# A change to a kernel

A Trainium2 kernel in raw Bass. Each change is traced through the code before it is run; then its result is given, and at the end why.

## The inputs

From the reference program:

~~~python
D_MODEL = 1024
BATCH = 1
SEQ = 256
DEPTH = 2
D_PLE = 256
HEAD_DIM = 64
FOX_WIDTH = D_MODEL // 2
FOX_HEADS = FOX_WIDTH // HEAD_DIM
HGRN_WIDTH = D_MODEL // 2
HGRN_HEADS = HGRN_WIDTH // HEAD_DIM
HGRN_KEY_DIM = HEAD_DIM
HGRN_VAL_DIM = HEAD_DIM
D_MIX = FOX_WIDTH + HGRN_WIDTH
IN_SPLIT_SIZES = (FOX_WIDTH, FOX_WIDTH, FOX_WIDTH, FOX_HEADS, HGRN_WIDTH, HGRN_WIDTH, HGRN_WIDTH, HGRN_WIDTH)
D_IN = sum(IN_SPLIT_SIZES)
IN_SPLIT_IDX = tuple(int(v) for v in np.cumsum(IN_SPLIT_SIZES)[:-1])
Q_BLOCK = 128
CHUNK = 64
D_FF = 2816
N_EXPERTS = 8
TOP_K = 2
D_EXPERT = 3584
N_DENSE = (DEPTH + 1) // 2
N_MOE = DEPTH // 2
EPS = 1e-6
kernel_name = "hybrid_fox_hgrn2_moe_ple_trunk"
_drawn_inputs = setup_inputs
def setup_inputs(seed: int = 0) -> dict:
    key = jax.random.key(seed)
    ks = jax.random.split(key, 21)
    def nrm(k, shape, scale):
        return jax.random.normal(k, shape, jnp.float32) * scale
    def gain(k, shape):
        return 1.0 + nrm(k, shape, 0.02)
    return {
        'x': nrm(ks[0], (BATCH, SEQ, D_MODEL), 1.0),
        'p': nrm(ks[1], (DEPTH, BATCH, SEQ, D_PLE), 1.0),
        'w_in': nrm(ks[2], (DEPTH, D_MODEL, D_IN), D_MODEL ** -0.5),
        'fox_gate_bias': 2.0 + nrm(ks[3], (DEPTH, FOX_HEADS), 0.5),
        'fox_out_gain': gain(ks[4], (DEPTH, FOX_WIDTH)),
        'hgrn_lb_logits': nrm(ks[5], (DEPTH, HGRN_WIDTH), 0.1),
        'hgrn_out_gain': gain(ks[6], (DEPTH, HGRN_WIDTH)),
        'w_out': nrm(ks[7], (DEPTH, D_MIX, D_MODEL), D_MIX ** -0.5),
        'mix_norm_gain': gain(ks[8], (DEPTH, D_MODEL)),
        'ffn_norm_gain': gain(ks[9], (DEPTH, D_MODEL)),
        'ple_norm_gain': gain(ks[10], (DEPTH, D_MODEL)),
        'w_ffn_gate': nrm(ks[11], (N_DENSE, D_MODEL, D_FF), D_MODEL ** -0.5),
        'w_ffn_up': nrm(ks[12], (N_DENSE, D_MODEL, D_FF), D_MODEL ** -0.5),
        'w_ffn_down': nrm(ks[13], (N_DENSE, D_FF, D_MODEL), D_FF ** -0.5),
        'w_router': nrm(ks[14], (N_MOE, D_MODEL, N_EXPERTS), D_MODEL ** -0.5),
        'w_exp_gate': nrm(ks[15], (N_MOE, N_EXPERTS, D_MODEL, D_EXPERT), D_MODEL ** -0.5),
        'w_exp_up': nrm(ks[16], (N_MOE, N_EXPERTS, D_MODEL, D_EXPERT), D_MODEL ** -0.5),
        'w_exp_down': nrm(ks[17], (N_MOE, N_EXPERTS, D_EXPERT, D_MODEL), D_EXPERT ** -0.5),
        'w_ple': nrm(ks[18], (DEPTH, D_PLE, D_MODEL), D_PLE ** -0.5),
        'w_ple_gate': nrm(ks[19], (DEPTH, D_MODEL, D_MODEL), D_MODEL ** -0.5),
        'final_norm_gain': gain(ks[20], (D_MODEL,)),
    }
def setup_inputs(seed=0):
    import zlib
    import numpy as np
    out = dict(_drawn_inputs(seed))
    spreads = {}
    factors = {'hgrn_out_gain': 4.846,
     'ple_norm_gain': 40.115,
     'final_norm_gain': 25.621,
     'ffn_norm_gain': 2.877,
     'fox_out_gain': 2.723}
    for name, (base, spread) in spreads.items():
        noise = np.random.default_rng([zlib.crc32(name.encode()), seed]).standard_normal(out[name].shape)
        drawn = base * np.exp(spread * noise) if base else spread * noise
        out[name] = __import__('jax').numpy.asarray(drawn.astype(out[name].dtype))
    for name, factor in factors.items():
        out[name] = (out[name] * factor).astype(out[name].dtype)
    return out
~~~

## The kernel

This version passes the check below. Parts that the changes do not touch are left out, as marked.

~~~python
from contextlib import ExitStack
import concourse.bass as bass
from concourse import mybir
P = 128
DEPTH = 2
SEQ = 256
TT = SEQ // P
D = 1024
KT = D // P
DPLE = 256
PKT = DPLE // P
HD = 64
NH = 8
W = NH * HD
NP = NH // 2
# ... lines 16 to 19 left out
NC = 512
HALF = KT // 2
# ... lines 22 to 27 left out
CAP = 96
MORE = (SEQ - 1) // CAP
OVER = (2 * SEQ) // (CAP + 1)
# ... lines 31 to 34 left out
LEVELS = [1, 2, 4, 8, 16, 32, 64]
NL = len(LEVELS) + 1
STEPS = len(LEVELS) + 3
# ... lines 38 to 42 left out
U32 = mybir.dt.uint32
# ... lines 44 to 51 left out
ROW_HGRN = ROW_FOX + DEPTH * NP
ROW_LB = ROW_HGRN + DEPTH * NP
# ... lines 54 to 82 left out
NSTATIC = len(STATIC)
TAIL = ple_chunks(1)
TURN_NORM = [0, 2, 3, 4, 6, 7]
TURN_MIX = [1, 5]
MOE_NORM = 4
def split_before(turn):
# ... lines 89 to 94 stand in the diff
    return STATIC.index(key) + 1
def trunk(nc, x, p, w_in, fox_gate_bias, fox_out_gain, hgrn_lb_logits, hgrn_out_gain, w_out,
          mix_norm_gain, ffn_norm_gain, ple_norm_gain, w_ffn_gate, w_ffn_up, w_ffn_down, w_router,
          w_exp_gate, w_exp_up, w_exp_down, w_ple, w_ple_gate, final_norm_gain, out):
    ctx = ExitStack()
    with ctx:
# ... lines 101 to 112 left out
        uTh = sb("uTh", [P, KT, SEQ], F32R)
        uTl = sb("uTl", [P, KT, SEQ], F32R)
        hTr_at = (nc.sbuf_base + 31) // 32 * 32
        hTr = sb("hTr", [P, 2, TT * NC], F32R)
# ... lines 117 to 119 left out
        scores = sb("scores", [P, TT, NH, P])
# ... lines 121 to 123 left out
        masks = sb("masks", [P, NL, P])
        causal = sb("causal", [P, P])
        before = sb("before", [P, P])
# ... lines 127 to 134 left out
        lb = sb("lb", [P, DEPTH, NP])
        oml = sb("oml", [P, DEPTH, NP])
# ... lines 137 to 154 left out
        qT = region(0, NP, SEQ)
        kT = region(1024, NP, SEQ)
        fv = region(2048, TT, W)
        hqT = region(3072, NP, SEQ)
# ... lines 159 to 161 left out
        keyT = region(7168, NP, SEQ)
        spans, span_at = {}, 8192
        for m in LEVELS[1:]:
            spans[m] = region(span_at, NP * SEQ // m)
            span_at += NP * SEQ // m
        fT = region(9216, NP, SEQ)
        spans[1] = region(9216, NP * SEQ)
        qP = region(11264, NP, SEQ)
# ... lines 170 to 176 left out
        ffT = [hTr[:, i, :].rearrange("p (t c n) -> p t c n", t=TT, c=4) for i in range(2)]
# ... lines 178 to 184 left out
        exs = [region(512 * i, NC)[0:CAP, :] for i in range(2)]
        exh = [region(1024 + 512 * i, NC)[0:CAP, :] for i in range(2)]
        sel = region(2048, TT, P)
        xg = region(4096, D)
        ysb = region(5120, D)
        back = [region(6144, 2, D), region(10240, 2, D)]
# ... lines 191 to 198 stand in the diff
        def bank(b, *shape):
            if len(shape) == 2:
                return psum[b][:, 0:shape[0] * shape[1]].rearrange("p (a b) -> p a b", a=shape[0])
            return psum[b][:, :]
        at = [0]
# ... lines 204 to 215 left out
        lba, lbb, lbc = stat(2 * NP), stat(2 * NP), stat(NP)
        logit, top, topf = stat(2 * NE), stat(2 * NE), stat(2 * NE)
        topi = small[:, at[0]:at[0] + 2 * NE].bitcast(U32)
# ... lines 219 to 228 left out
        get_row, put_row = (small[:, at[0] + k:at[0] + k + 1].bitcast(U32) for k in range(2))
# ... lines 230 to 294 left out
        sel_ready, row_ps, get_ready, put_ready, xT_ps, euh_ready, eul_ready = (sem(n) for n in (
            "sel_ready", "row_ps", "get_ready", "put_ready", "xT_ps", "euh_ready", "eul_ready"))
        exsil, exh_ready, exT_ps, exT_hi, exT_ready = (sem(n) for n in ("exsil", "exh_ready", "exT_ps", "exT_hi", "exT_ready"))
# ... lines 298 to 302 left out
        def source(key):
            kind, l, c, hf = key
# ... lines 305 to 378 left out
        def _(pool):
# ... lines 380 to 393 left out
            nc.gpsimd.memset(scores[:, :, :, :], 0.0).then_inc(zeroed, 1)
# ... lines 395 to 409 left out
            nc.gpsimd.affine_select(out=pick[:, :, :], in_=pick[:, :, :], compare_op=ALU.not_equal, fill=1.0,
                                    base=-HD, pattern=[[-1, NH], [0, P]], channel_multiplier=1).then_inc(consts, 1)
# ... lines 412 to 414 left out
            for i, m in enumerate(LEVELS):
                nb = P // (2 * m)
                v = masks[:, i, :].rearrange("p (b u m) -> p b u m", u=2, m=m)[:, :, 1, :]
                nc.gpsimd.affine_select(out=v, in_=v, compare_op=ALU.is_ge, fill=1.0, base=-m,
                                        pattern=[[-2 * m, nb], [0, m]], channel_multiplier=1).then_inc(consts, 1)
                built += 1
                pool.wait_ge(consts, built)
                nc.gpsimd.affine_select(out=v, in_=v, compare_op=ALU.is_ge, fill=0.0, base=0,
                                        pattern=[[-2 * m, nb], [0, m]], channel_multiplier=1).then_inc(consts, 1)
                built += 1
            assert built == CONSTS
            def fetch(i, turns):
# ... lines 427 to 429 left out
                nc.gpsimd.indirect_dma_start(xg[0:CAP, :], None, tok, bass.IndirectOffsetOnAxis(ap=get_row[0:CAP, :], axis=0)).then_inc(xg_in, 16)
# ... lines 431 to 445 left out
            with pool.Fori(0, last_item) as i:
# ... lines 447 to 451 left out
                nc.gpsimd.indirect_dma_start(ybuf, bass.IndirectOffsetOnAxis(ap=put_row[0:CAP, :], axis=0), ysb[0:CAP, :], None).then_inc(scattered, 16)
            fetch(n_items, n_items * 2)
        @block.scalar
        def _(act):
# ... lines 456 to 459 left out
            for r0, g in ((ROW_FOX, fox_out_gain), (ROW_HGRN, hgrn_out_gain), (ROW_LB, hgrn_lb_logits)):
                act.dma_start(rows[r0:r0 + DEPTH * NP, :], g.rearrange("l (k p) -> (l k) p", p=P)).then_inc(vec_in, 16)
# ... lines 462 to 473 left out
            def hi_upto(m):
                while ahead[0] <= min(m, NSTATIC - 1):
# ... lines 476 to 479 left out
                    nc.scalar.activation(whi[:, n % SPLIT, :], raw[:, n % RAW, :], ACT.Copy).then_inc(hi_a, 1)
                    ahead[0] += 1
            def hi(n, i):
# ... lines 483 to 485 left out
                nc.scalar.activation(whi[:, s % SPLIT, :], raw[:, s % RAW, :], ACT.Copy).then_inc(hi_a, 1)
            def hi_parts(turn, t):
                for q in range(2):
                    act.wait_ge(tmp_ready, 4 * turn + 2 * t + q + 1)
                    s = slice(t * P, (t + 1) * P)
                    nc.scalar.activation(uTh[:, 4 * q:4 * q + 4, s], uT[:, 4 * q:4 * q + 4, s], ACT.Copy).then_inc(uh_ready, 1)
            def unit_exp(l, u):
# ... lines 493 to 495 left out
                t, par, heads = UNITS[u]
# ... lines 497 to 501 left out
            def pT_out(l, u):
                act.wait_ge(pT_psum[l], u + 1)
                nc.scalar.activation(probsT[u], bank(SBANK[u], 4, P), ACT.Copy).then_inc(pT_ready[l], 1)
            def head_square(l, j, b, ready, count):
                act.wait_ge(ready, count)
                nc.scalar.activation(sq[:, j % 2, :], bank(b), ACT.Square, scale=HD ** -0.5).then_inc(hsq[l], 1)
# ... lines 508 to 513 left out
            def head_hi(l, j):
                half, t = 1 - j // 2, j % 2
                act.wait_ge(tmp_ready, 4 * TURN_MIX[l] + j + 1)
                s = (slice(None), slice(4 * half, 4 * half + 4), slice(t * P, (t + 1) * P))
                nc.scalar.activation(uTh[s], uT[s], ACT.Copy).then_inc(uh_ready, 1)
            def mixer(l):
                first = STATIC.index(("in", l, "hg", 0))
                def out_of(to, b, func, scale, ready, count):
                    act.wait_ge(ready, count)
                    nc.scalar.activation(to, b, func, scale=scale).then_inc(proj_a[l], 1)
# ... lines 524 to 529 left out
                for c in range(2):
# ... lines 531 to 533 left out
                    nc.scalar.activation(keyT[:, 2 * c:2 * c + 2, :], b, ACT.Sigmoid, scale=-1.0).then_inc(proj_a[l], 1)
# ... lines 535 to 544 left out
                if l == 0:
                    act.wait_ge(consts, CONSTS)
                    nc.scalar.activation(pickr[:, :, :], pick[:, :, :], ACT.Copy)
                act.wait_ge(negc_ready[l], 1)
                nc.scalar.activation(negr[:, 0, :], negc[:, :], ACT.Copy).then_inc(negh_ready[l], 1)
                for j, (to, scale) in enumerate(((hqT, 1.0), (qT, HD ** -0.5), (kT, 1.0))):
                    for c in range(2):
                        u = 5 + 2 * j + c
                        out_of(to[:, 2 * c:2 * c + 2, :], bank(u % 4, 2, SEQ), ACT.Copy, scale, consumed, first + u)
                        hi_upto(first + u + (4 if j == 0 and c == 0 else 5))
                for par in range(2):
                    act.wait_ge(lev[l], 2 * (STEPS - 1) + par + 1)
                    nc.scalar.activation(cross[:, par::2, :], bank(step_bank(STEPS - 1) + par, NP, P), ACT.Copy).then_inc(cross_ready[l], 1)
                hi_upto(first + 16)
                out_of(hv[:, 0, :], bank(3), ACT.Copy, 1.0, tile0_in[l], 2)
                unit_exp(l, 0)
                unit_exp(l, 1)
                out_of(hv[:, 1, :], bank(0), ACT.Copy, 1.0, consumed, first + 12)
# ... lines 563 to 570 left out
                out_of(fv[:, 0, :], bank(1), ACT.Copy, 1.0, tile0_in[l], 3)
# ... lines 572 to 577 left out
                out_of(fv[:, 1, :], bank(2), ACT.Copy, 1.0, consumed, first + 14)
# ... lines 579 to 582 left out
                if l == 1:
                    act.dma_start(gainrow, ffn_norm_gain[1].rearrange("(a d) -> a d", a=1).to_broadcast([P, D])).then_inc(gainrow_in, 16)
# ... lines 585 to 596 left out
                head_hi(l, 3)
            def p_hi(l):
                act.wait_ge(pT_ps[l], 1)
                nc.scalar.activation(pT[0][:, :, :], bank(P_BANK[l], PKT, SEQ), ACT.Copy).then_inc(pT_hi[l], 1)
            def gate(l, t, n, *ready):
                act.wait_ge(*ready)
# ... lines 603 to 609 stand in the diff
                norm(0, t)
            for t in range(TT):
                hi_upto(t)
                hi_parts(TURN_NORM[0], t)
            hi_upto(2)
            mixer(0)
# ... lines 616 to 639 left out
            def hidden_hi(r):
                nt = 2 * ff_halves(r)
                hi_upto(done(("fg", 0, r + 1, 0) if r + 1 < FFR else ("fu", 0, r, ff_halves(r) - 1)) + 1)
                for t in range(TT):
                    act.wait_ge(ffT_ps, 2 * r + t + 1)
                    nc.scalar.activation(ffT[0][:, t, 0:nt, :], bank(2 + t, 4, P)[:, 0:nt, :], ACT.Copy).then_inc(ffT_hi, 1)
# ... lines 646 to 651 left out
            for t in range(TT):
                act.wait_ge(ffT_ps, 2 * (FFR - 1) + t + 1)
                nc.scalar.activation(lastT[0][:, t, :, :], bank(2 + t, 4, P)[:, 0:2, :], ACT.Copy).then_inc(ffT_hi, 1)
# ... lines 655 to 675 left out
            hi_upto(pe0 + 6)
            gate(0, 1, 1, consumed, pe0 + 5)
            nc.scalar.preload_act_table(ACT.Sqrt)
            act.wait_ge(h_ready[3], 4)
            norm(3, 1)
            hi_parts(TURN_NORM[3], 1)
# ... lines 682 to 688 stand in the diff
                    s = slice(t * P, (t + 1) * P)
                    nc.scalar.activation(uTh[:, 4 * q:4 * q + 4, s], bank(4 + 2 * t + q, 4, P), ACT.Copy).then_inc(uh_ready, 1)
            def y_out(i):
                act.wait_ge(consumed, i * EXP_LOADS + (NSTATIC + EXP_LOADS))
                act.wait_ge(scattered, i * 16 + 16)
                for q in range(2):
                    nc.scalar.activation(ysb[0:CAP, q * NC:(q + 1) * NC], bank(5 + q)[0:CAP, :], ACT.Copy).then_inc(y_ready, 1)
# ... lines 696 to 707 left out
            act.dma_start(gainrow, ple_norm_gain[1].rearrange("(a d) -> a d", a=1).to_broadcast([P, D])).then_inc(gainrow_in, 16)
            act.dma_start(fgain, final_norm_gain.rearrange("(a d) -> a d", a=1).to_broadcast([P, D])).then_inc(fgain_in, 16)
# ... lines 710 to 712 left out
            for q in range(2):
                nc.scalar.activation(ysb[:, q * NC:(q + 1) * NC], ident[:, :].unsqueeze(1).to_broadcast([P, 4, P]), ACT.Copy).then_inc(y_ready, 1)
# ... lines 715 to 719 left out
            def item(i, ahead):
                for n, (kind, r, hf) in enumerate(EXP_ORDER):
                    if kind == "g" and hf == 0 and r >= 1:
                        turn_hi(i, r - 1)
                    if kind == "g" and hf == 1:
                        act.wait_ge(consumed, i * EXP_LOADS + (NSTATIC + n + 1))
                        nc.scalar.activation(exs[r % 2], bank(r % 2)[0:CAP, :], ACT.Silu).then_inc(exsil, 1)
# ... lines 727 to 774 left out
        def _(dve):
# ... lines 776 to 787 left out
            def lo_part(n):
                return V.tensor_tensor(wlo[:, n % RAW, :], raw[:, n % RAW, :], whi[:, n % SPLIT, :].bitcast(F32),
                                       ALU.subtract).then_inc(lo_ready, 1)
# ... lines 791 to 830 left out
            def gains_rest(turn, t):
                for q in range(2):
                    s = (slice(None), slice(4 * q, 4 * q + 4), slice(t * P, (t + 1) * P))
                    dve.wait_ge(uh_ready, split_before(turn) + 2 * t + q + 1)
                    V.tensor_tensor(uTl[s], uT[s], uTh[s].bitcast(F32), ALU.subtract).then_inc(uT_ready, 1)
# ... lines 836 to 838 left out
            def rows_to_get(i, b):
# ... lines 840 to 843 left out
                V.tensor_scalar(get_row[0:CAP, :], get_row[0:CAP, :], 1, None, ALU.logical_shift_right).then_inc(get_ready, 1)
            def rows_to_put(i):
# ... lines 846 to 850 left out
                V.scalar_tensor_tensor(put_row[0:CAP, :], row_sb[0:CAP, :], -2.0, unused[0:CAP, :], ALU.add, ALU.add).then_inc(put_ready, 1)
# ... lines 852 to 854 left out
            def choose_slots():
                for t in range(TT):
                    V.tensor_scalar(sel[:, t, 0:CAP], iota[:, 0:CAP], iitem[:, t:t + 1], None, ALU.is_equal).then_inc(sel_ready, 1)
# ... lines 858 to 867 left out
            def add_to_h(t, n, of, ready):
                hv_ = h[:, t, n * NC:(n + 1) * NC]
                V.tensor_tensor(hv_, of, hv_, ALU.add).then_inc(ready, 1)
# ... lines 871 to 873 left out
            def lower_bounds():
# ... lines 875 to 878 left out
                link(V.tensor_tensor(lb[:, 1, :], lbb[:, NP:2 * NP], lbc, ALU.mult))
                link(V.tensor_scalar(oml[:, :, :], lb[:, :, :], -1.0, 1.0, ALU.mult, ALU.add))
            def mixer(l):
# ... lines 882 to 884 left out
                if l == 1:
                    for m in range(NP):
                        V.tensor_scalar(fT[:, m, :], fT[:, m, :], oml[:, l, m:m + 1], lb[:, l, m:m + 1], ALU.mult, ALU.add).then_inc(dchain, 1)
                        chain[0] += 1
                    for m in range(NP):
                        V.tensor_scalar(keyT[:, m, :], keyT[:, m, :], oml[:, l, m:m + 1], None, ALU.mult).then_inc(
                            key_ready if m == NP - 1 else dchain, 1)
                        chain[0] += 0 if m == NP - 1 else 1
# ... lines 893 to 904 left out
                for m in LEVELS[:-1]:
# ... lines 906 to 908 left out
                link(V.scalar_tensor_tensor(small_fg[0], small_fg[0], 0.0, small_fg[1], ALU.min, ALU.subtract))
                link(V.tensor_tensor_scan(small_fg[1], ones[:, :], small_fg[0], 0.0, ALU.mult, ALU.add))
                V.tensor_scalar(negc[:, :], small_fg[1], -1.0, None, ALU.mult).then_inc(negc_ready[l], 1)
                def unit_max(u):
                    t, par, heads = UNITS[u]
# ... lines 914 to 916 left out
                    cm = causal[:, :].unsqueeze(1).to_broadcast([P, len(heads), P])
# ... lines 918 to 920 left out
                def decay(i):
                    m = LEVELS[i]
                    dve.wait_ge(lev[l], 2 * (i + 3))
                    pair = spans[m].rearrange("p (b u) -> p b u", u=2)
                    nb = NP * SEQ // (2 * m)
                    later, earlier = (pair[:, :, k].unsqueeze(2).to_broadcast([P, nb, m]) for k in (1, 0))
                    (_, kl), (qu, _) = halves(keyT, m), halves(qP, m)
                    V.tensor_tensor(kl, kl, later, ALU.mult).then_inc(x_ready[l], 1)
                    V.tensor_tensor(qu, qu, earlier, ALU.mult).then_inc(x_ready[l], 1)
                def take(s):
# ... lines 931 to 933 left out
                    for par in range(2):
                        dve.wait_ge(lev[l], 2 * s + par + 1)
                        if s < 2:
                            mask = masks[:, NL - 1, :].bitcast(U32).unsqueeze(1).to_broadcast([P, NP, P])
                            V.copy_predicated(scores[:, s, par::2, :], mask, bank(b + par, NP, P)).then_inc(lev_d[l], 1)
# ... lines 939 to 948 stand in the diff
                    dve.wait_ge(hsq[l], j + 1)
                    link(V.tensor_reduce(hm[:, c], sq[:, j % 2, :].rearrange("p (h d) -> p h d", d=HD), AX, ALU.add))
                    if j >= 2:
                        r = rsum[:, (j - 2) * NH:(j - 1) * NH]
                        dve.wait_ge(probs_ready[l], NH * (j - 1))
# ... lines 954 to 957 left out
                def head_norm(j):
                    half, t = 1 - j // 2, j % 2
                    c = slice(j * NH, (j + 1) * NH)
# ... lines 961 to 963 left out
                    v = un[:, t, half * W:(half + 1) * W]
                    vt = v.rearrange("p (h d) -> p h d", h=NH)
                    y = hy[:, c].unsqueeze(2).to_broadcast([P, NH, HD])
                    if half == 0:
                        V.tensor_tensor(vt, bank(FOX_BANK[t], NH, HD), y, ALU.mult).then_inc(mix_ready[l], 1)
                    else:
                        link(V.tensor_tensor(vt, bank(HGRN_BANK[t], NH, HD), y, ALU.mult))
                        V.tensor_tensor(v, v, hgate[:, t, :], ALU.mult).then_inc(mix_ready[l], 1)
                def head_part(j):
                    half, t = 1 - j // 2, j % 2
                    return slice(None), slice(4 * half, 4 * half + 4), slice(t * P, (t + 1) * P)
                def head_gained(j):
                    half, t = 1 - j // 2, j % 2
                    row = (ROW_FOX if half == 0 else ROW_HGRN) + l * NP
                    dve.wait_ge(uT_psum, 4 * TURN_MIX[l] + j + 1)
                    g = vec[:, row:row + 4].unsqueeze(2).to_broadcast([P, 4, P])
                    V.tensor_tensor(uT[head_part(j)], bank((FOX_BANK if half == 0 else HGRN_BANK)[t], 4, P), g, ALU.mult).then_inc(tmp_ready, 1)
                def head_rest(j):
                    s = head_part(j)
                    dve.wait_ge(uh_ready, split_before(TURN_MIX[l]) + j + 1)
                    V.tensor_tensor(uTl[s], uT[s], uTh[s].bitcast(F32), ALU.subtract).then_inc(uT_ready, 1)
                lo_upto(first + 9)
                dve.wait_ge(negh_ready[l], 1)
                V.tensor_tensor(negr[:, 1, :], negc[:, :], negr[:, 0, :].bitcast(F32), ALU.subtract).then_inc(negl_ready[l], 1)
# ... lines 988 to 1046 left out
            def p_lo(l):
                dve.wait_ge(pT_hi[l], 1)
                V.tensor_tensor(pT[1][:, :, :], bank(P_BANK[l], PKT, SEQ), pT[0][:, :, :].bitcast(F32), ALU.subtract).then_inc(pT_rd[l], 1)
# ... lines 1050 to 1071 left out
            V.tensor_tensor(lba[:, 0:NP], l0, lbc, ALU.subtract).then_inc(dchain, 1)
            chain[0] += 1
            V.tensor_tensor(lba[:, NP:2 * NP], l1, lbc, ALU.subtract).then_inc(lb_max, 1)
# ... lines 1075 to 1100 left out
            def hidden_lo(r):
                nt = 2 * ff_halves(r)
                lo_upto(done(("fu", 0, r, ff_halves(r) - 1)) + (2 if r + 1 < FFR else 1))
                for t in range(TT):
                    dve.wait_ge(ffT_hi, 2 * r + t + 1)
                    V.tensor_tensor(ffT[1][:, t, 0:nt, :], bank(2 + t, 4, P)[:, 0:nt, :], ffT[0][:, t, 0:nt, :].bitcast(F32),
                                    ALU.subtract).then_inc(ffT_ready, 1)
# ... lines 1108 to 1113 left out
            for t in range(TT):
                dve.wait_ge(ffT_hi, 2 * (FFR - 1) + t + 1)
                V.tensor_tensor(lastT[1][:, t, :, :], bank(2 + t, 4, P)[:, 0:2, :], lastT[0][:, t, :, :].bitcast(F32),
                                ALU.subtract).then_inc(ffT_ready, 1)
# ... lines 1118 to 1165 left out
            V.tensor_tensor(gdiff, top2[:, :, 1], top2[:, :, 0], ALU.subtract).then_inc(rdiff, 1)
            for t in range(TT):
                c = slice(t * NE, (t + 1) * NE)
# ... lines 1169 to 1177 left out
            for t in range(TT):
                V.tensor_scalar(sel[:, t, 0:CAP], iota[:, 0:CAP], table[:, t, 0:1], None, ALU.is_equal).then_inc(sel_ready, 1)
            for k in range(MORE):
                V.tensor_scalar(over[:, k * NE:(k + 1) * NE], bank(RANKS)[:, 2 * NE:3 * NE], float((k + 1) * CAP), None, ALU.is_gt).then_inc(dchain, 1)
            chain[0] += MORE
            dve.wait_ge(dchain, chain[0])
            link(V.tensor_tensor_scan(nover, ones[:, 0:MORE * NE], over, 0.0, ALU.mult, ALU.add))
# ... lines 1185 to 1193 stand in the diff
            lo(3, 0)
            def gates_known():
                dve.wait_ge(rexp, 1)
                link(V.tensor_scalar(g1, gexp, 1.0, None, ALU.add))
                link(V.reciprocal(g1, g1))
                link(V.tensor_tensor(g2, gexp, g1, ALU.mult))
            def gates_of_tile(t):
                c = slice(t * NE, (t + 1) * NE)
                link(V.tensor_scalar(table[:, 4 + t, :], oh1[:, c], g1[:, t:t + 1], None, ALU.mult))
                link(V.scalar_tensor_tensor(table[:, 4 + t, :], oh2[:, c], g2[:, t:t + 1], table[:, 4 + t, :], ALU.mult, ALU.add))
            def over_item(n):
                link(V.scalar_tensor_tensor(hot, nover, float(n + 1), over, ALU.is_equal, ALU.mult))
                link(V.tensor_reduce(above[:, n:n + 1], hot[:, NE:MORE * NE], AX, ALU.add))
                hots = hot.rearrange("p (m b) -> p m b", m=MORE).unsqueeze(1).to_broadcast([P, FIELDS, MORE, NE])
                link(V.tensor_tensor(tprod, table.unsqueeze(2).to_broadcast([P, FIELDS, MORE, NE]), hots, ALU.mult))
                link(V.tensor_reduce(items[:, :, NE + n], tprod.rearrange("p a m b -> p a (m b)"), AX, ALU.add))
            def table_piece(n):
# ... lines 1211 to 1220 left out
                elif n == OVER_AT + OVER:
                    ranks_over = items[:, 0:2, NE:ITEMS]
                    link(V.scalar_tensor_tensor(ranks_over, above.unsqueeze(1).to_broadcast([P, 2, OVER]), -float(CAP), ranks_over, ALU.mult, ALU.add))
                    link(V.tensor_scalar(ranks_over, ranks_over, -float(CAP), None, ALU.add))
                    V.tensor_copy(item_expert[:, 0:ITEMS], items[:, FIELDS - 1, 0:ITEMS]).then_inc(table_ready, 1)
            def select(i):
                V.tensor_scalar(iitem.unsqueeze(2), items[:, 0:6, bass.ds(i, 1)], 1.0, None, ALU.mult).then_inc(mchain, 1)
# ... lines 1228 to 1233 left out
            def last_slots():
                link(V.tensor_scalar(tokf[0:CAP, 1:2], tokf[0:CAP, 0:1], -float(P), None, ALU.add))
                for t in range(TT):
                    V.tensor_scalar(slot_of[0:CAP, t, :], iota[0:CAP, :], tokf[0:CAP, t:t + 1], gate_of[0:CAP, :], ALU.is_equal, ALU.mult).then_inc(slot_ready, 1)
# ... lines 1238 to 1244 left out
            def last_rest(t):
                for q in range(2):
                    s = (slice(None), slice(4 * q, 4 * q + 4), slice(t * P, (t + 1) * P))
                    dve.wait_ge(uh_ready, split_before(TURN_NORM[5]) + 2 * t + q + 1)
                    V.tensor_tensor(uTl[s], bank(4 + 2 * t + q, 4, P), uTh[s].bitcast(F32), ALU.subtract).then_inc(uT_ready, 1)
# ... lines 1250 to 1256 stand in the diff
                    if n == PUT_AT:
                        rows_to_put(i)
                    if n == SELECT_AT:
                        select(i + 1)
                    if n == SELECT_AT + 2:
                        rows_to_get(i + 1, 7)
                    if kind == "u" and hf == 1:
                        dve.wait_ge(exsil, i * EXR + (r + 1))
                        dve.wait_ge(consumed, i * EXP_LOADS + (NSTATIC + n + 1))
                        V.tensor_tensor(exh[r % 2], bank(2 + r % 2)[0:CAP, :], exs[r % 2], ALU.mult).then_inc(exh_ready, 1)
# ... lines 1267 to 1308 left out
            for j, (c0, n) in enumerate(LAST_PARTS):
                dve.wait_ge(ple_sig[1], 4 + j)
                s = slice(c0, c0 + n)
# ... lines 1312 to 1330 left out
        def _(pe):
            T = nc.tensor
# ... lines 1333 to 1340 left out
            def product(o, sth, stl, mvh, mvl, start, stop):
                T.matmul(o, sth, mvh, start=start, stop=False)
                T.matmul(o, sth, mvl, start=False, stop=False)
                return T.matmul(o, stl, mvh, start=False, stop=stop)
# ... lines 1345 to 1350 left out
            def one_tile(o, w, t, hf, nk):
                wh, wl = w
                s = slice(t * P, (t + 1) * P)
                for k in range(nk):
                    kk = hf * HALF + k
                    last = product(o, uTh[:, kk, s], uTl[:, kk, s], wh[:, k, :], wl[:, k, :], start=kk == 0, stop=kk == KT - 1)
# ... lines 1357 to 1361 left out
            def mixer(l):
# ... lines 1363 to 1373 left out
                def transposed(name, c, between=None):
                    o = bank(begin(), 2, SEQ)
                    wh, wl = arrived(("in", l, name, c))
                    for m in range(2):
                        s = slice(m * P, (m + 1) * P)
                        for k in range(KT):
                            last = product(o[:, m, :], wh[:, k, s], wl[:, k, s], uTh[:, k, :], uTl[:, k, :],
# ... lines 1381 to 1390 left out
                def forget(c0, n):
                    pe.wait_ge(wfg_in[l], 32)
                    for k in range(KT):
                        last = T.matmul(bank(2)[:, c0:c0 + n], wfg[:, k, :], uT[:, k, c0:c0 + n], start=k == 0, stop=k == KT - 1)
                    if c0 + n == SEQ:
                        last.then_inc(fgp[l], 1)
                def step(s):
# ... lines 1398 to 1404 left out
                        pe.wait_ge(lev_d[l], 2 * (s - 1))
                    if 2 <= s < STEPS - 1:
                        m = LEVELS[s - 2]
                        for t in range(TT):
                            for hp in range(NP):
                                for par in range(2):
# ... lines 1411 to 1417 stand in the diff
                    right, ts_, tt_ = (hqT, s, s) if s < 2 else (qP, 0, 1)
                    for hp in range(NP):
                        for par in range(2):
                            b = bank(b0 + par, NP, P)
                            r = slice(par * HD, (par + 1) * HD)
                            last = T.matmul(b[:, hp, :], keyT[r, hp, ts_ * P:(ts_ + 1) * P],
                                            right[r, hp, tt_ * P:(tt_ + 1) * P], start=True, stop=True)
                            if hp == NP - 1:
                                last.then_inc(lev[l], 1)
                def pair_logits(i):
# ... lines 1428 to 1440 left out
                    for j in range(len(some)):
                        both = []
                        for u in (u0, u0 + 1):
                            both.append((bank(SBANK[u])[:, j * n:(j + 1) * n], slice(UNITS[u][1] * HD, (UNITS[u][1] + 1) * HD), UNITS[u][2][j]))
                        for o, r, hd in both:
                            T.matmul(o, qT[r, hd // 2, t * P:(t + 1) * P], kT[r, hd // 2, 0:n], start=True, stop=False)
                        for o, r, hd in both:
                            if t == 0:
                                last = T.matmul(o, pickr[r, hd, :].bitcast(F32), negc[r, 0:n], start=False, stop=True)
                            else:
                                T.matmul(o, pickr[r, hd, :], negr[r, 0, 0:n], start=False, stop=False)
                                last = T.matmul(o, pickr[r, hd, :], negr[r, 1, 0:n], start=False, stop=True)
                            if j == len(some) - 1:
                                last.then_inc(logits[l], 1)
                def pair_turn(i):
                    for u in (2 * i, 2 * i + 1):
                        pe.wait_ge(probs_ready[l], sum(len(UNITS[k][2]) for k in range(u + 1)))
                        for c in range(4):
                            last = T.transpose(bank(SBANK[u], 4, P)[:, c, :], probs[u % 2][:, c * P:(c + 1) * P], ident[:, :])
                        last.then_inc(pT_psum[l], 1)
                def attend(t):
# ... lines 1462 to 1464 left out
                    for u in ((0, 1) if t == 0 else (2, 3, 4, 5)):
                        for i, hd in enumerate(UNITS[u][2]):
                            for kt in range(nk):
                                last = T.matmul(bank(FOX_BANK[t])[:, hd * HD:(hd + 1) * HD], probsT[u][:, i * nk + kt, :],
                                                fv[:, kt, hd * HD:(hd + 1) * HD], start=kt == 0, stop=kt == nk - 1)
                    last.then_inc(fox_o[l], 1)
                def recur(t):
# ... lines 1472 to 1475 left out
                    for hd in range(NH):
                        o = bank(HGRN_BANK[t])[:, hd * HD:(hd + 1) * HD]
                        if t == 1:
                            T.matmul(o, cross[:, hd, :], hv[:, 0, hd * HD:(hd + 1) * HD], start=True, stop=False)
                        last = T.matmul(o, scores[:, t, hd, :], hv[:, t, hd * HD:(hd + 1) * HD], start=t == 0, stop=True)
                    last.then_inc(hgrn_o[l], 1)
                def head_turn(j):
                    half, t = 1 - j // 2, j % 2
# ... lines 1484 to 1489 left out
                def out_part(n, hf, t):
                    pe.wait_ge(uT_ready, split_before(TURN_MIX[l]) + 2 * (1 - hf) + t + 1)
                    wh, wl = arrived(("out", l, n, hf))
                    s = slice(t * P, (t + 1) * P)
                    for k in range(HALF):
                        kk = hf * HALF + k
# ... lines 1496 to 1501 left out
                def first_tiles(b):
# ... lines 1503 to 1527 left out
                    T.transpose(bank(2)[:, 0:P], rows[:, :], ident[:, :]).then_inc(vec_T, 1)
                    pe.wait_ge(lo_ready, 2)
                    some(0, 1, uTh, wl1, stop=True).then_inc(tile0_in[l], 1)
                    some(1, 1, uTh, wl1)
                    pe.wait_ge(uT_ready, 3)
                    some(1, 0, uTl, wh0).then_inc(consumed, 1)
                    pe.wait_ge(uT_ready, 4)
                    some(1, 1, uTl, wh1, stop=True).then_inc(consumed, 1)
# ... lines 1536 to 1612 left out
            def embed(l, w, t):
                wh, wl = w
# ... lines 1615 to 1638 left out
            T.transpose(bank(0)[:, 0:GAINS], rows[0:GAINS, :], ident[0:GAINS, 0:GAINS]).then_inc(vec_T, 1)
# ... lines 1640 to 1650 left out
            def down_part(w, t, cc, c, of, start, stop):
                wh, wl = w
# ... lines 1653 to 1735 left out
            T.matmul(bank(RANKS)[:, 0:NE], before[:, :], s0, start=True, stop=True)
            warm(10)
            pe.wait_ge(sel_count, 2)
            T.matmul(bank(RANKS)[:, NE:2 * NE], before[:, :], s1, start=True, stop=False)
            T.matmul(bank(RANKS)[:, NE:2 * NE], one, s0, start=False, stop=True)
            T.matmul(bank(RANKS)[:, 2 * NE:3 * NE], one, s0, start=True, stop=False)
            T.matmul(bank(RANKS)[:, 2 * NE:3 * NE], one, s1, start=False, stop=True).then_inc(ranks, 1)
            def rows_of_item(i, b):
                pe.wait_ge(sel_ready, i * 2 + 2)
                for t in range(TT):
                    last = T.matmul(bank(b)[0:CAP, 0:2], sel[:, t, 0:CAP], iitem[:, 2 + t:5 + t:2], start=t == 0, stop=t == TT - 1)
                last.then_inc(row_ps, 1)
            def turn_tokens(i):
                pe.wait_ge(xg_in, i * 16)
                for q in range(2):
                    for c in range(4):
                        k = 4 * q + c
                        last = T.transpose(bank(TOKENS[q], 4, CAP)[:, c, :], xg[0:CAP, k * P:(k + 1) * P], ident[0:CAP, 0:CAP])
# ... lines 1754 to 1756 left out
            for q in range(2):
                for c in range(4):
                    k = 4 * q + c
                    for t in range(TT):
                        last = T.matmul(bank(TOKENS[q], 4, CAP)[:, c, :], un[:, t, k * P:(k + 1) * P], sel[:, t, 0:CAP], start=t == 0, stop=t == TT - 1)
# ... lines 1762 to 1768 left out
            with pe.Fori(0, n_items) as i:
# ... lines 1770 to 1772 left out
                def turn(r):
                    pe.wait_ge(exh_ready, i * EXR + (r + 1))
                    for c in range(4):
                        last = T.transpose(bank(4, 4, CAP)[:, c, :], exh[r % 2][:, c * P:(c + 1) * P], ident[0:CAP, 0:CAP])
                    last.then_inc(exT_ps, 1)
                pe.wait_ge(euh_ready, i * 2 + 2)
                pe.wait_ge(eul_ready, i * 2 + 2)
                for n, (kind, r, hf) in enumerate(EXP_ORDER):
                    if kind == "d":
                        if hf == 0:
                            pe.wait_ge(exT_ready, i * EXR + (r + 1))
                        if r == 0 and hf == 0:
                            pe.wait_ge(y_ready, i * 2 + 2)
                        wh, wl = chunk_in(n, 2)
                        end = n == EXP_LOADS - 1
# ... lines 1788 to 1794 stand in the diff
                            pe.wait_ge(exh_ready, i * EXR + (r - 1))
# ... lines 1796 to 1802 stand in the diff
                        turn(r - 1)
                    if n == SELECT_AT + 1:
                        rows_of_item(i + 1, 7)
                    if n == LAST_UP:
                        turn_tokens(i + 1)
                    if n == LAST_UP + 1:
# ... lines 1809 to 1812 left out
            pe.wait_ge(euh_ready, n_items * 2 + 2)
            pe.wait_ge(eul_ready, n_items * 2 + 2)
            pe.wait_ge(slot_ready, TT)
            for t in range(TT):
                for q in range(2):
                    if t == 0:
                        pe.wait_ge(y_ready, n_items * 2 + (1 + q))
                    T.matmul(bank(LAST_BANK[t][q]), slot_of[0:CAP, t, :], ysb[0:CAP, q * NC:(q + 1) * NC], start=True, stop=True).then_inc(last_y, 1)
# ... lines 1821 to 1825 left out
            for j, (c0, n) in enumerate(LAST_PARTS):
                for hf in range(2):
                    wh, wl = tail_in(3 + hf)
                    for k in range(HALF):
                        kk = hf * HALF + k
                        c = slice(c0 - NC, c0 - NC + n)
                        last = product(bank(LAST_GATE[j])[:, 0:n], uTh[:, kk, P:2 * P], uTl[:, kk, P:2 * P], wh[:, k, c], wl[:, k, c],
                                       start=kk == 0, stop=kk == KT - 1)
                last.then_inc(last_gate, 1)
UNITS = [(0, 0, [0, 2, 4, 6]), (0, 1, [1, 3, 5, 7]),
# ... lines 1836 to 1847 left out
TOKENS = [7, 3]
# ... lines 1849 to 1852 left out
CONSTS = 6 + 2 * len(LEVELS)
# ... lines 1854 to 1875 left out
~~~

## The check

Each version is built for the chip and then run in the instruction-level simulator with its race detector on. The run must end, and the outputs must be finite and agree with the reference within bounds. A version can fail by a data race, a semaphore race, a deadlock, NaN or inf, wrong values, a read of memory that it has not written, or a refusal by the build. The simulator fills memory that was never written with NaN and refuses most reads of bytes that still belong to an earlier tile.

## Change 1, to the kernel above

~~~diff
--- before.py
+++ after.py
@@ -89,6 +89,8 @@
     return 4 * turn - (4 if turn > TURN_NORM[MOE_NORM] else 0)
 def step_bank(s):
     return 6 if s % 2 == 1 else 4
+def early_keys(s):
+    return P - LEVELS[s - 2]
 def decayed_to(s):
     return 1 + 2 * (s - 2)
 def done(key):
@@ -191,8 +193,8 @@
         slot_of = region(2304, TT, P)
         zrow = region(8192, D)
         gainrow = region(8192, D)
-        uTeh, uTel = uTh[:, :, 0:CAP], uTl[:, :, 0:CAP]
-        exhT = [[hTr[:, i, r * NC:r * NC + 4 * CAP].rearrange("p (c n) -> p c n", c=4) for i in range(2)] for r in range(2)]
+        uTeh, uTel = uTh[:, :, 0:P], uTl[:, :, 0:P]
+        exhT = [[hTr[:, i, r * NC:(r + 1) * NC].rearrange("p (c n) -> p c n", c=4) for i in range(2)] for r in range(2)]
         fgain = region(9216, D)
         fout = region(1024, TT, D)
         psum = [ctx.enter_context(nc.psum_tensor(f"bank{i}", [P, NC], F32)) for i in range(8)]
@@ -603,7 +605,7 @@
                 nc.scalar.activation(sig[:, t, n * NC:(n + 1) * NC], bank(4 + 2 * t + n), ACT.Sigmoid).then_inc(ple_sig[l], 1)
             def turn_hi(i, r):
                 act.wait_ge(exT_ps, i * EXR + (r + 1))
-                nc.scalar.activation(exhT[r % 2][0], bank(4, 4, CAP), ACT.Copy).then_inc(exT_hi, 1)
+                nc.scalar.activation(exhT[r % 2][0][:, :, 0:CAP], bank(4, 4, CAP), ACT.Copy).then_inc(exT_hi, 1)
             act.wait_ge(eps_ready, 1)
             for t in range(TT):
                 act.wait_ge(x_in[t], 16)
@@ -682,7 +684,7 @@
             mixer(1)
             def tokens_hi(i, q):
                 act.wait_ge(xT_ps, i * 2 + (q + 1))
-                nc.scalar.activation(uTeh[:, 4 * q:4 * q + 4, :], bank(TOKENS[q], 4, CAP), ACT.Copy).then_inc(euh_ready, 1)
+                nc.scalar.activation(uTeh[:, 4 * q:4 * q + 4, 0:CAP], bank(TOKENS[q], 4, CAP), ACT.Copy).then_inc(euh_ready, 1)
             def last_hi(t):
                 for q in range(2):
                     act.wait_ge(uT_psum, 4 * TURN_NORM[5] + 2 * t + q + 1)
@@ -939,10 +941,11 @@
                         else:
                             m = LEVELS[s - 2]
                             nb = P // (2 * m)
-                            mask = masks[:, s - 2, :].rearrange("p (b u m) -> p b u m", u=2, m=m)[:, :, 1, :].bitcast(U32)
-                            mask = mask.unsqueeze(1).to_broadcast([P, TT * NP, nb, m])
-                            to = scores.rearrange("p t h n -> p (t h) n")[:, par::2, :].rearrange("p a (b u m) -> p a b u m", u=2, m=m)[:, :, :, 1, :]
-                            of = bank(b + par)[:, 0:TT * NP * HD].rearrange("p (a b m) -> p a b m", a=TT * NP, m=m)
+                            keys = slice(0, early_keys(s))
+                            mask = masks[keys, s - 2, :].rearrange("p (b u m) -> p b u m", u=2, m=m)[:, :, 1, :].bitcast(U32)
+                            mask = mask.unsqueeze(1).to_broadcast([early_keys(s), TT * NP, nb, m])
+                            to = scores[keys].rearrange("p t h n -> p (t h) n")[:, par::2, :].rearrange("p a (b u m) -> p a b u m", u=2, m=m)[:, :, :, 1, :]
+                            of = bank(b + par)[keys, 0:TT * NP * HD].rearrange("p (a b m) -> p a b m", a=TT * NP, m=m)
                             V.copy_predicated(to, mask, of).then_inc(lev_d[l], 1)
                 def mean_square(j):
                     c = slice(j * NH, (j + 1) * NH)
@@ -1185,9 +1188,12 @@
             for k in range(2):
                 V.tensor_scalar(item_expert[:, ITEMS + k:ITEMS + k + 1], nover[:, MORE * NE - 1:MORE * NE], float(NE - k), None, ALU.add).then_inc(count_ready, 1)
             V.tensor_copy(iitem[:, 0:4], table[:, 0:4, 0]).then_inc(first_rows, 1)
+            for r in range(2):
+                for half in range(2):
+                    V.memset(exhT[r][half][:, :, CAP:P].bitcast(F32), 0.0)
             def tokens_lo(i, q):
                 dve.wait_ge(euh_ready, i * 2 + (q + 1))
-                V.tensor_tensor(uTel[:, 4 * q:4 * q + 4, :], bank(TOKENS[q], 4, CAP), uTeh[:, 4 * q:4 * q + 4, :].bitcast(F32),
+                V.tensor_tensor(uTel[:, 4 * q:4 * q + 4, 0:CAP], bank(TOKENS[q], 4, CAP), uTeh[:, 4 * q:4 * q + 4, 0:CAP].bitcast(F32),
                                 ALU.subtract).then_inc(eul_ready, 1)
             for q in range(2):
                 tokens_lo(0, q)
@@ -1250,7 +1256,7 @@
             def item(i, ahead, between=None):
                 def turn_lo(r):
                     dve.wait_ge(exT_hi, i * EXR + (r + 1))
-                    V.tensor_tensor(exhT[r % 2][1], bank(4, 4, CAP), exhT[r % 2][0].bitcast(F32), ALU.subtract).then_inc(exT_ready, 1)
+                    V.tensor_tensor(exhT[r % 2][1][:, :, 0:CAP], bank(4, 4, CAP), exhT[r % 2][0][:, :, 0:CAP].bitcast(F32), ALU.subtract).then_inc(exT_ready, 1)
                 for n, (kind, r, hf) in enumerate(EXP_ORDER):
                     if kind == "g" and hf == 0 and r >= 1:
                         turn_lo(r - 1)
@@ -1411,7 +1417,7 @@
                                     b = bank(b0 + par, TT * NP, HD)
                                     r = slice(par * HD, (par + 1) * HD)
                                     later = qP[r, hp, t * P:(t + 1) * P].rearrange("p (b u m) -> p b u m", u=2, m=m)[:, :, 1, :]
-                                    last = T.matmul(b[:, t * NP + hp, :], keyT[r, hp, t * P:(t + 1) * P], later, start=True, stop=True)
+                                    last = T.matmul(b[0:early_keys(s), t * NP + hp, :], keyT[r, hp, t * P:t * P + early_keys(s)], later, start=True, stop=True)
                                     if t == TT - 1 and hp == NP - 1:
                                         last.then_inc(lev[l], 1)
                         return
@@ -1788,7 +1794,7 @@
                         for c, q in [(c, q) for c in range(2) for q in range(2)]:
                             cc = 2 * hf + c
                             s = slice(q * NC, (q + 1) * NC)
-                            last = product(bank(5 + q)[0:CAP, :], exhT[r % 2][0][:, cc, :], exhT[r % 2][1][:, cc, :], wh[:, c, s], wl[:, c, s],
+                            last = product(bank(5 + q), exhT[r % 2][0][:, cc, :], exhT[r % 2][1][:, cc, :], wh[:, c, s], wl[:, c, s],
                                            start=r == 0 and cc == 0, stop=end and c == 1)
                     else:
                         if hf == 0 and r >= 2:
@@ -1796,7 +1802,7 @@
                         wh, wl = chunk_in(n, HALF)
                         for k in range(HALF):
                             kk = hf * HALF + k
-                            last = product(bank((0 if kind == "g" else 2) + r % 2)[0:CAP, :], uTeh[:, kk, :], uTel[:, kk, :],
+                            last = product(bank((0 if kind == "g" else 2) + r % 2), uTeh[:, kk, :], uTel[:, kk, :],
                                            wh[:, k, :], wl[:, k, :], start=kk == 0, stop=kk == KT - 1)
                     last.then_inc(consumed, 1)
                     if kind == "g" and hf == 0 and r >= 1:
~~~

### Trace

1. The hunks, in order.
   - `early_keys(s)` is new: `P - LEVELS[s - 2]`.
   - `uTeh, uTel` become columns 0:128 of `uTh`, `uTl`. `exhT` becomes four 128-column blocks per 512-column part of `hTr`, in place of four of 96.
   - `turn_hi` and `tokens_hi` (ScalarE) keep writing CAP columns, by slicing.
   - `take(s)`: mask, destination and PSUM source are cut to partitions `0:early_keys(s)`.
   - VectorE gains four memsets of `exhT[r][half][:, :, CAP:P]`. `tokens_lo` and `turn_lo` slice to CAP.
   - `step(s)`: stationary columns and output partitions are cut to `early_keys(s)`.
   - Down products write all of `bank(5 + q)`; gate and up products write all of banks 0 to 3.
   - No semaphore changes.

2. Values of `early_keys`. `LEVELS` has 7 entries, so `STEPS = 10`, and the guard `2 <= s < STEPS - 1` gives s = 2..8. The values are 127, 126, 124, 120, 112, 96 and 64. The index `s - 2` runs 0..6, in range.

3. Are wanted keys lost? The mask for level m covers queries in the later half (`u=1`) of each block of 2m. The first select has `base=-m`, partition multiplier 1 and pattern `-2m` on b. With `is_ge`, it keeps the old value where p >= 2mb + m and fills 1 elsewhere. The second fills 0 where p < 2mb. Assuming a cleared start, ones stand at 2mb <= p < 2mb + m. The largest is at b = nb - 1: p = P - 2m + m - 1 = P - m - 1. For m = 1 that is 126, for m = 8 it is 119, for m = 64 it is 63. Keys at or above P - m are never copied under the old mask, so the cut loses nothing. Their places in `scores` hold what the pool memset and the other steps leave there, as before.

4. Are the cut operands consistent? At s = 2 the matmul takes `keyT[r, hp, t*128 : t*128+127]`, [64, 127], with moving [64, 64], into `b[0:127, t*4+hp, :]`. The output is [127, 64], at most 512 columns over all eight slots: one bank. At s = 8 it is M = 64, output partitions 0:64. Starts stay at partition 0. Both parities write separate banks, `b0 + par`, so the two row tiles (rows 0 and 64) do not share one.

5. Does `take` read PSUM that was not written? At s = 2 the source is `bank(b + par)[0:127, 0:512]`, and eight matmuls wrote exactly 127 partitions over 8 × 64 columns before `lev` was incremented. At s = 5 both sides use 120, at s = 8 both use 64. The mask broadcast has shape `[early_keys(s), 8, nb, m]`, the destination after `par::2` on 16 (t h) pairs is 8, and the source is 8, nb, m. They match. `start=True` sets has-written bits on whole quadrants according to the Trainium skill's PSUM page, so partition 127 could carry stale data with its bit set; every product here starts anew with `start=True`, and no later read goes past 126.

6. The widened `uTeh`: who wrote columns 96:128 of `uTh` and `uTl`? `tokens_hi` writes only 0:96. `split_before` subtracts 4 after `TURN_NORM[4] = 6`, so turn 6 contributes no split there. The last full writes in the printed lines are those of turn 5: `head_hi` with t = 0 writes columns 0:128 of both halves, and `head_rest` the same in `uTl`. These are finite F32R values. PE already waited for them in `out_part` (`uT_ready`), and that wait follows `uh_ready` through VectorE. PE's new reads come later in its own stream.

7. Can a later writer race with the wider read? `last_hi(0)` rewrites 0:128 of `uTh`. It waits `uT_psum`, a PE increment for turn 7, issued after the loop's products; the old read of 0:96 needed the same order. No printed writer touches only 96:128 during the items. Closed on the printed lines.

8. Do stale columns reach a result? Stationary columns 96..127 become output partitions 96..127. `nc.scalar.activation(exs[r % 2], bank(r % 2)[0:CAP, :], ...)` and the `exh` multiply read 0:96 only. `y_out` reads `bank(5 + q)[0:CAP, :]`. A column of the stationary operand influences only its own output row, so rows 0..95 are unchanged.

9. Bank 3 is also `TOKENS[1]`, where a transpose fills 128 partitions × 384 columns. Does the wider up product clash? EXR is 3584/512 = 7, so r = 6 uses bank 2 and r = 5 bank 3. `turn(5)` at g of r = 6 waits `exh_ready` for r = 5, so bank 3 is read before `turn_tokens(i + 1)`. The next item waits `euh_ready` and `eul_ready` at `i*2 + 2` before products, so both readers of all 128 partitions are done. Banks 5 and 6 wait `y_ready` at `i * 2 + 2`. Each pair overlapped already in partitions 0:96, so the existing waits cover the fourth quadrant.

10. `exhT` layout. `hTr` is [128, 2, 1024]. For r = 0 the slice is 0:512, for r = 1 it is 512:1024, reshaped to 4 × 128: in bounds. The columns 384:512 and 896:1024 were outside the old slices. Does something else live there in the expert phase? The printed other view is `ffT`, of layer 0. `hTr_at` hints at an overlay whose use is left out, so nothing more can be said of it.

11. Are columns 96:128 written before PE reads them? The four memsets cover r = 0, 1 and half = 0, 1, each [128, 4, 32]. PE reads `exhT[r % 2][0][:, cc, :]` after `exT_ready >= i*EXR + (r+1)`. That increment sits on `turn_lo`, a later instruction on VectorE. The memsets carry no increment. Is the order good? The Trainium skill's PSUM page calls the VectorE queue strict FIFO, and its VectorE page says the next op does not start until the pipe empties unless it is not held, so start order alone is not a completion. In time the distance is long: `tokens_lo`, further linked ops and whole gate products lie between. Several instructions between also wait on earlier VectorE increments (`link_row`, `mchain`). As for the detector, ScalarE's `pickr` copy also has no increment, and PE reads it after a later ScalarE increment (`negh_ready`), so in-order completion is how that engine's signal is accepted here. Closed for VectorE by the same kind of queue.

12. The memset against neighbours. Before it, `V.tensor_copy(iitem...)`, a different buffer. After it, `tokens_lo` on `uTel`. The first ScalarE write to `exhT` waits `exT_ps`, whose PE transpose waits `exh_ready` from VectorE, later than the memsets; and its columns 0:96 are disjoint. Earlier readers of `hTr` were PE products of layer 0's feed-forward, long before `ranks` which VectorE has had to await to read `bank(RANKS)`.

13. Is the memset legal? It is a 4-byte SBUF write through `.bitcast(F32)`, value 0, aligned. The destination is then read as F32R by PE. The kernel otherwise fills F32R tensors with instructions that write F32R; whether the builder objects to zeros written through an F32 view is not shown, and the Trainium skill does not say. Zero is exact in any rounding, so values are sound. Loop-carried state: later items write only 0:96, so the zeros last.

14. Down product: stationary is [128, 128], output `bank(5+q)`, 128 × 512, started at r = 0, cc = 0 and accumulated over the same 128 partitions each time. Rows 96..127 are sums of zeros. Finite.

15. Weighing: no certain fault. Residual risks are the F32 view memset of an F32R buffer, and an unseen tenant of the former gaps in `hTr`. The riskiest new access, PE's read of `exhT` columns 96:128, is closed by the four memsets ahead of `turn_lo ... then_inc(exT_ready, 1)`. The forecast is a pass.

Verdict before the run: it passes the check (chance of passing: 77 in 100).

### Result

The version passed the check. It also gave the right result on a Trainium2 chip.

## Why change 1 passed

A near version read memory that it had not written, or went out of bounds:

~~~text
RuntimeError: Attempt to read data for sbuf tensor hTr (id: 13) accessed memory that's potentially conflicting with
  - attT_50 (line 119, 
~~~

From that version to this one:

~~~diff
--- before.py
+++ after.py
@@ -1189,4 +1189,7 @@
                 V.tensor_scalar(item_expert[:, ITEMS + k:ITEMS + k + 1], nover[:, MORE * NE - 1:MORE * NE], float(NE - k), None, ALU.add).then_inc(count_ready, 1)
             V.tensor_copy(iitem[:, 0:4], table[:, 0:4, 0]).then_inc(first_rows, 1)
+            for r in range(2):
+                for half in range(2):
+                    V.memset(exhT[r][half][:, :, CAP:P].bitcast(F32), 0.0)
             def tokens_lo(i, q):
                 dve.wait_ge(euh_ready, i * 2 + (q + 1))
~~~

The riskiest place is the down product. Its stationary operands are now `exhT[r % 2][0][:, cc, :]` and `exhT[r % 2][1][:, cc, :]`, 128 columns each, while `turn_hi` and `turn_lo` write only `0:CAP`, that is 0 to 95. Columns 96 to 127 of every block need another writer under the name `hTr`.

The added `V.memset(exhT[r][half][:, :, CAP:P].bitcast(F32), 0.0)` is that writer: four memsets, each covering four blocks of 32 columns. They stand on VectorE before every `turn_lo`, whose `exT_ready` increment TensorE waits for. Later items write only 0 to 95, so the zeros stay.

The near version differs only by lacking this loop. Its read of `hTr` was refused as potentially conflicting with `attT_50`: bytes in `hTr` still counted as that tensor's. The message does not print the reading instruction; it is likely the first down product. The deciding rule is the checker's, from the message and the stated check: bytes must have been last written under the tensor that reads them.

`uTeh` needs no such fill, because `head_hi` and `head_rest` wrote all 128 columns of the first tile in `uTh` and `uTl`. The key cut is safe because the level-m mask ends at key P - m - 1, inside `early_keys`.

The trace in hindsight. The forecast was right. Step 11 decided it: the four memsets cover columns 96 to 127 before `exT_ready`.

Step 5 is false in "no later read goes past 126": the `cross` copy of the kernel's step s = 9 reads all 128 partitions. It is safe because the matmul of s = 9 uses 128 key columns and writes them all.

Step 10 left a tenant of `hTr` open; the message names one, `attT_50`, and the pass shows that the memset clears that conflict. Step 12 is incomplete: it names only layer 0's feed-forward as earlier readers of `hTr`, while the message shows that `attT_50` still held some of those bytes. The lines with `attT` are left out, so the order after its readers rests on the pass. The doubt in step 13 about the F32 view is settled: the build took it. Step 9's EXR of 7 rests on a left-out line.

To carry over. When a matmul's stationary view is widened past the columns its producers fill, find a write to the added columns under that same tensor name, ahead of the semaphore the matmul waits on and, where the buffer shares its bytes with another tensor, after that tensor's last write to them.
